# A change to a kernel

A Trainium2 kernel in raw Bass. Each change is traced through the code before it is run; then its result is given, and at the end why.

## The inputs

From the reference program:

~~~python
D_MODEL = 1024
BATCH = 1
SEQ = 512
DEPTH = 2
GRID_W = 64
CTX_LEN = 256
N_MOD = 9
D_FF = 2816
MACARON = 0.5
A_HEADS = 8
QK_NOPE = 64
QK_ROPE = 32
V_DIM = 64
Q_RANK = 384
KV_RANK = 256
A_WIDTH = A_HEADS * V_DIM
ATTN_SCALE = 1.0 / math.sqrt(QK_NOPE + QK_ROPE)
ROPE_BASE = 10000.0
Q_BLOCK = 128
CHUNK = 128
B_GROUPS = 4
B_GROUP_CH = 128
B_WIDTH = B_GROUPS * B_GROUP_CH
OFF_KV = Q_RANK
OFF_KR = Q_RANK + KV_RANK
OFF_B = OFF_KR + QK_ROPE
IN_E = OFF_B + 2 * B_WIDTH
CONV_W = 31
LN_EPS = 1e-5
RMS_EPS = 1e-6
ALPHA = (2 * DEPTH) ** 0.25
BETA = (8 * DEPTH) ** -0.25
N_EVEN = (DEPTH + 1) // 2
N_ODD = DEPTH // 2
_first_inputs = first_inputs
_narrow_inputs = first_inputs
DEPTH_2 = 1
GLA_HEADS = 4
GLA_DK = 128
GLA_DV = 128
GLA_RANK = 16
GLA_TAU = 16.0
GLA_CHUNK = 16
DIL_PATTERNS = ((128, 1), (512, 4), (2048, 16))
DIL_GROUPS = 3
DIL_HEADS = 4
DIL_DH = 128
DIL_BLOCK = 128
N_GROUPS = 4
EXPERTS_PER_GROUP = 8
N_EXPERTS = N_GROUPS * EXPERTS_PER_GROUP
TOP_K = 2
def setup_inputs(seed=0):
    out = dict(first_inputs(seed))
    for name, value in second_inputs(seed + 1).items():
        if name != "x":
            out[name + "_2"] = value
    return out
def setup_inputs(seed=0):
    import zlib
    import numpy as np
    out = dict(_drawn_inputs(seed))
    spreads = {}
    factors = {'gla_out_norm_g_2': 3.579,
     'dil_q_norm_g_2': 8.0,
     'dil_k_norm_g_2': 8.0,
     'b_branch_gate_2': 8.0,
     'b_router_group_2': 6.793,
     'b_router_expert_2': 6.36,
     'norm2_g_2': 2.827}
    for name, (base, spread) in spreads.items():
        noise = np.random.default_rng([zlib.crc32(name.encode()), seed]).standard_normal(out[name].shape)
        drawn = base * np.exp(spread * noise) if base else spread * noise
        out[name] = jnp.asarray(drawn.astype(out[name].dtype))
    for name, factor in factors.items():
        out[name] = (out[name] * factor).astype(out[name].dtype)
    return out
~~~

## The kernel

This version passes the check below. Parts that the changes do not touch are left out, as marked.

~~~python
import math
from contextlib import ExitStack
import concourse.bass as bass
from concourse import mybir
P = 128
ACT = mybir.ActivationFunctionType
ALU = mybir.AluOpType
AXX = mybir.AxisListType.X
F32 = mybir.dt.float32
F32R = mybir.dt.float32r
U32 = mybir.dt.uint32
I32 = mybir.dt.int32
D = 1024
KD = D // P
# ... lines 15 to 19 left out
KF = FF // P
FG = 8
FGS, FREST = KF // FG, KF % FG
# ... lines 23 to 38 left out
EXPERTS = 32
EG = 8
NG = 4
# ... lines 42 to 47 stand in the diff
           ("dil_k_norm_g_2", 3), ("b_branch_gate_2", 16), ("norm2_g_2", 8)]
COLUMN = {}
# ... lines 50 to 56 left out
    def sem(self, name):
        s = self.nc.alloc_semaphore(name)
        self.stage_sems.append(s)
        return s
# ... lines 61 to 64 left out
class Extra:
    def __init__(self, layer, first, count, conds, early=False):
        self.layer, self.first, self.count, self.conds, self.early = layer, first, count, conds, early
FIRST_MOD = 12
MOD_IN_F00 = Extra(0, FIRST_MOD, 8, 2)
MOD_IN_F01 = Extra(1, 0, 4, 1, early=True)
MOD_IN_F10 = Extra(1, 12, 8, 1, early=True)
CH = FG + 4
def extras_of(n, extra):
    if extra is None:
        return [0] * (n + 4)
    steps = n if extra.early and n < FG else n + 3
    each, more = divmod(extra.count, steps)
    return [each + (c < more) for c in range(steps)] + [0] * (n + 4 - steps)
# ... lines 79 to 86 left out
class WeightRing:
    def __init__(self, ring, landed):
        self.ring, self.landed = ring, landed
        self.sections, self.total, self.issued, self.taken, self.entered = [], 0, 0, 0, 0
        self.used = {}
# ... lines 92 to 94 left out
    def _load(self, sp, n, i, r):
        base, per, _, _, source = self.sections[n]
# ... lines 97 to 100 left out
        elif base + per * i + r >= SLOTS:
            before = base + per * i + r - SLOTS
# ... lines 103 to 110 left out
        for n, (base, per, bodies, tail, _) in enumerate(self.sections):
# ... lines 112 to 133 left out
        base, per, bodies, tail, _ = self.sections[self.entered - 1]
# ... lines 135 to 155 left out
def span(at, n):
    return slice(at, at + n) if isinstance(at, int) else bass.ds(at, n)
def sweep(w, cols=256):
# ... lines 159 to 179 left out
    def ffn_plan(l, s, extra=None):
# ... lines 181 to 196 left out
        w.plan(FGS, 0, group(0, FG), per=len(group_loads(FG, extra)))
        w.plan(0, len(group_loads(FREST, extra)), group(FGS, FREST), per=2 * len(group_loads(FG, extra)))
# ... lines 199 to 214 left out
        at = (1 - r % 2) * D + (r // 2) * 256 + i * 512
# ... lines 216 to 241 left out
    for idx in range(first, last):
        x = mod[:, 0:conds, 8 * idx:8 * idx + 8]
        if idx in (1, 4, 7):
            link(dve.tensor_scalar(x, x, 1.0, None, ALU.add))
        if idx in (2, 8):
            link(dve.tensor_scalar(x, x, 0.5, None, ALU.mult))
def load_and_modulate(k, chosen, gate_rows):
    nc, a, W = k.nc, k.a, k.weights
    NT = T0 // P
    with ExitStack() as st:
        sb = lambda n, shape, dt=F32: st.enter_context(nc.sbuf_tensor(n, shape, dt))
# ... lines 253 to 256 left out
        sem = lambda n: k.sem(f"ld_{n}")
        s_x = [sem(f"tokens{i}") for i in range(NT // 2)]
# ... lines 259 to 267 stand in the diff
        cols = half(6)[:, 0:144].rearrange("p (m w) -> p m w", w=2)
        turned = lambda j: half((4, 5, 7)[j % 3])
        FIRST = ("c", "c_ctx")
        COLUMNS = {KD + 1: (0, 6), KD + 2: (6, 11), KD + 3: (11, 16)}
        def x_part(j):
            t, h = divmod(j, 2)
            return k.X[:, 4 * h:4 * h + 4, t * P:(t + 1) * P], turned(j).rearrange("p (a b) -> p a b", a=4)
        @block.sync
        def _(sp):
            for name in FIRST:
                sp.dma_start(vec[COLUMN[name]:COLUMN[name] + KD, 0, :], k.flat[name]).then_inc(s_first, 16)
            sp.dma_start(k.ident[:], a["k_ident"]).then_inc(s_con, 16)
# ... lines 280 to 283 left out
        def _(pool):
            pool.memset(k.ones[:], 1.0).then_inc(s_clear, 1)
# ... lines 286 to 289 left out
            for name, count in VECTORS:
                if name in FIRST:
                    continue
                done = 0
                while done < count:
                    row = COLUMN[name] + done
                    m = min(P - row % P, count - done)
                    pool.dma_start(vec[row % P:row % P + m, row // P, :], k.flat[name][done:done + m, :]).then_inc(s_vec, 16)
# ... lines 298 to 303 stand in the diff
                return pe.transpose(half(6)[:, at:at + P], vec[:, c, :], k.ident[:])
            def turn_tokens(j):
# ... lines 306 to 308 left out
                if j >= 3:
                    pe.wait_ge((s_xa, s_xd)[(j - 3) % 2], (j - 3) // 2 + 1)
                for c in range(4):
                    ins = pe.transpose(turned(j)[:, c * P:(c + 1) * P], rows[:, t, (4 * h + c) * P:(4 * h + c + 1) * P], k.ident[:])
                ins.then_inc(s_xt, 1)
            def product(n):
                for piece in range(2):
# ... lines 316 to 321 left out
                    ins.then_inc(s_done, 1)
            pe.wait_ge(s_con, 16)
            pe.wait_ge(s_first, 32)
            pe.transpose(half(6)[:, 512 - 2 * KD:512], vec[0:2 * KD, 0, :], k.ident[0:2 * KD, 0:2 * KD]).then_inc(s_vt, 1)
# ... lines 326 to 328 left out
            for n in range(FIRST_MOD):
# ... lines 330 to 341 left out
                if n == KD - 1:
                    pe.wait_ge(s_xa, NT)
                    pe.wait_ge(s_xd, NT)
                if n == KD + 1:
                    pe.wait_ge(s_row, 4)
                    pe.wait_ge(s_vc, 2)
                if n in COLUMNS:
                    for m in range(*COLUMNS[n]):
# ... lines 350 to 355 stand in the diff
                raw = W.take(act)
                for at in (0, 1024):
                    if n >= 2:
                        act.wait_ge(s_done, 2 * n - 3 + at // 1024)
                    act.activation(w_hi[:, n % 2, at:at + 1024], raw[:, at:at + 1024], ACT.Copy).then_inc(s_hi, 1)
# ... lines 361 to 363 left out
            act.wait_ge(s_pad, 1)
            act.activation(cond4[:, :, 0:2], k.cond[:].rearrange("p w k -> p k w"), ACT.Copy).then_inc(s_chi, 1)
            for j in range(0, 2 * NT, 2):
                act.wait_ge(s_xt, j + 1)
                act.activation(*x_part(j), ACT.Copy).then_inc(s_xa, 1)
            for n in range(FIRST_MOD):
                chunk_hi(n)
                if n == KD:
                    act.wait_ge(s_done, 2 * KD)
                    for r in (0, 2):
                        act.activation(mrows[:, 512 * r:512 * r + 512], half(r), ACT.Copy).then_inc(s_row, 1)
            act.wait_ge(s_done, 2 * FIRST_MOD)
            act.activation(gate_rows[:, 0:512], half(4), ACT.Copy).then_inc(s_gate, 1)
            act.wait_ge(s_gate, 1)
        @block.vector
        def _(dve):
# ... lines 380 to 398 left out
            for c in range(FIRST_MOD):
# ... lines 400 to 403 left out
                if c == KD:
                    dve.wait_ge(s_done, 2 * KD)
                    for r in (1, 3):
                        dve.tensor_copy(mrows[:, 512 * r:512 * r + 512], half(r)).then_inc(s_row, 1)
                    dve.wait_ge(s_vt, 3)
                    dve.tensor_copy(k.col[:, 512:COL_TILES * P], half(6)[:, 0:COL_TILES * P - 512]).then_inc(s_vc, 1)
            dve.wait_ge(s_cols, len(COLUMNS))
            dve.wait_ge(s_vc, 2)
            finish_modulation(dve, link, k.mod[0], cols, k.b_mod(0), 0, 2, 2)
            dve.wait_ge(s_done, 2 * FIRST_MOD)
            link(dve.tensor_copy(gate_rows[:, 512:1024], half(5)))
def idle_products(k, pe, bank, n):
    for _ in range(n):
        pe.matmul(bank[:, 0:P], k.ident[:], k.ones[:], start=True, stop=True)
def unread(k):
    return k.PS[2][:, 7 * P:]
def split_product(pe, bank, w_hi, w_lo, x_hi, x_lo, halves, start, stop):
    passes = ((w_hi, x_hi), (w_hi, x_lo), (w_lo, x_hi))
    for n, (w, x) in enumerate(passes):
        for at, width in halves:
# ... lines 424 to 429 stand in the diff
    halves = [(0, 512)] + ([(512, T - 512)] if T > 512 else [])
    mod = k.mod[l]
    per = len(group_loads(FG, extra))
    assert per % SLOTS == 0 and FREST >= 4
    with ExitStack() as st:
        sb = lambda n, shape, dt: st.enter_context(nc.sbuf_tensor(f"{name}_{n}", shape, dt))
# ... lines 436 to 439 left out
        sem = lambda n: k.sem(f"{name}_{n}")
        s_hi, s_lo, s_mod, s_xhi, s_xlo, s_tile, s_silu, s_mul, s_fhi, s_flo, s_scaled, s_add = (
# ... lines 442 to 444 left out
        s_acc, s_col, s_ch, s_sum = sem("modulation_sums"), sem("modulation_columns"), sem("chain"), sem("x_sum")
# ... lines 446 to 453 stand in the diff
        CREDIT = 2
# ... lines 455 to 471 left out
        def _(pe):
            def group(i, n):
                for c in range(n + 4):
# ... lines 475 to 479 left out
                    def free(b):
# ... lines 481 to 488 left out
                        elif f >= 2:
                            pe.wait_ge(s_mul, i * FG + (f - 1))
# ... lines 491 to 493 left out
                    if c == 1 and gate:
                        pe.wait_ge(s_gate, 1)
# ... lines 496 to 507 left out
                    else:
                        for b in range(2):
                            free(b)
# ... lines 511 to 531 stand in the diff
                    ins = pe.matmul(cols[:, 8 * (idx + 2) + m, :], rows[0:34, m * P:(m + 1) * P], chosen[0:34, :], start=True, stop=True)
                ins.then_inc(s_gcol, 1)
            idle_products(k, pe, G[0], 6)
# ... lines 535 to 540 stand in the diff
                rows = KD if c < n or c >= CH else n
                raw = W.take_in_loop(act, i, 2 + group_loads(n, extra).index(("ffn", c)) if c > 1 or i else c, per)
                act.activation(w_hi[:, c % 2, 0:rows * 256], raw[:, 0:rows * 256], ACT.Copy).then_inc(s_hi, 1)
            def group(i, n, last=False):
                for c in range(n + 4):
                    if c < n:
                        for b in range(2):
# ... lines 548 to 553 left out
                            else:
                                act.wait_ge(s_mul, i * FG + (f + 1))
# ... lines 556 to 575 left out
        def _(dve):
# ... lines 577 to 582 left out
            def group(i, n, last=False):
                for c in range(n + 4):
                    for b in range(2):
# ... lines 586 to 595 left out
                        elif c % 2:
                            dve.wait_ge(s_silu, i * FG + (f + 1))
                            dve.wait_ge(s_tile, i * (2 * CH) + (2 * c + b + 1))
                            dve.tensor_tensor(tmp[:, b, :], tmp[:, b, :], U[b][:, 0:T], ALU.mult).then_inc(s_mul, 1)
                            dve.wait_ge(s_fhi, i * FG + (f + 1))
                            dve.tensor_tensor(f_lo[:, f, :], tmp[:, b, :], f_hi[:, f, :].bitcast(F32), ALU.subtract).then_inc(s_flo, 1)
                    before = sum(extras_of(n, extra)[:c])
                    for q in range(before, before + extras_of(n, extra)[c]):
                        modulation(i, n, q)
                    if not last or c + 2 < n + 4:
                        chunk_lo(i, c + 2, n)
# ... lines 607 to 623 stand in the diff
                    dve.tensor_tensor(k.X[:, kk, 0:T], k.X[:, kk, 0:T], k.rstd[:, 0:T], ALU.mult).then_inc(s_nrm, 1)
            def modulated(kk):
# ... lines 626 to 646 left out
            if gate:
                dve.wait_ge(s_gcol, 1)
                finish_modulation(dve, lambda ins: chained(dve, s_ch, n, ins), mod, cols, k.b_mod(l), idx + 2, idx + 3, conds)
                dve.sem_inc(s_gate, 1)
            chunk_lo(0, 1, FG)
            dve.wait_ge(s_scaled, 1)
            with dve.Fori(0, FGS) as i:
# ... lines 654 to 660 stand in the diff
STEPS = dict(added=KD, summed=KD - 1, mean=1, centred=KD, squared=KD, acc=KD - 1, var=1, rs=1, root=2, scaled=KD, hi=KD, lo=KD, tiles=KD)
class Ledger:
    def __init__(self, k):
        self.sem = {n: [k.sem(f"norm_{n}{u}") for u in range(2)] for n in STEPS}
        self.chain, self.cols, self.rescaled, self.kept = (k.sem(f"norm_{n}") for n in ("chain", "columns", "rescaled", "kept"))
        self.done = {n: 0 for n in STEPS}
        self.norms, self.n_kept, self.n = 0, 0, [0]
class Boundary:
    def __init__(self, k, st, name, ledger, columns, bufs, operand, keeps=True, **changed):
        sb = lambda n: st.enter_context(k.nc.sbuf_tensor(f"{name}_{n}", [P, KD], F32))
        self.k, self.ledger, self.gain, self.shift, self.source = k, ledger, *columns, k.X
        self.h_hi, self.h_lo = operand
        self.R, self.ssq, self.sq, self.z = bufs
        self.A, self.B, self.AG, self.AB = (sb(n) for n in ("scale", "shift", "alpha_gain", "alpha_shift"))
        self.base = dict(ledger.done)
        for n, count in STEPS.items():
            ledger.done[n] += changed.get(n, count)
        ledger.norms += 1
        self.idle = dict(mean=0, var=0, lo=(0, 0))
        self.nth = ledger.norms
        self.kept_before = ledger.n_kept
        ledger.n_kept += KD if keeps else 0
# ... lines 683 to 693 left out
    def sums(self, u):
# ... lines 695 to 741 left out
        self.inc(dve.tensor_tensor(self.ssq, self.sq[:, 0, :] if kk == 1 else self.ssq, self.sq[:, kk, :], ALU.add), "acc", u)
# ... lines 743 to 759 left out
        at = self.half(u)
# ... lines 761 to 786 left out
class Modulated(Boundary):
    def __init__(self, k, st, name, ledger, l, idx, ln, bufs, operand, bias=None):
        super().__init__(k, st, name, ledger, [k.col[:, COLUMN[n] + ln:COLUMN[n] + ln + KD] for n in ("ln_g", "ln_b")], bufs, operand)
        self.mod, self.idx, self.bias = k.mod[l], idx, bias
    def columns(self, dve):
        link = lambda ins: chained(dve, self.ledger.chain, self.ledger.n, ins)
        j = 24 * self.idx
        shift, scale = self.mod[:, 0, j:j + 8], self.mod[:, 0, j + 8:j + 16]
        dve.tensor_tensor(self.A[:], self.gain, scale, ALU.mult)
        link(dve.tensor_tensor(self.B[:], self.shift, scale, ALU.mult))
        dve.tensor_tensor(self.B[:], self.B[:], shift, ALU.add)
        dve.tensor_scalar(self.AG[:], self.gain, ALPHA, None, ALU.mult)
        link(dve.tensor_scalar(self.AB[:], self.shift, ALPHA, None, ALU.mult))
        if self.bias is not None:
            link(dve.tensor_tensor(self.k.cond2[:], self.bias, self.mod[:, 0, j + 16:j + 24], ALU.mult))
            link(dve.tensor_tensor(self.AB[:], self.AB[:], self.k.cond2[:], ALU.add))
        dve.sem_inc(self.ledger.cols, 1)
class Activated(Boundary):
    def __init__(self, k, st, name, ledger, columns, bufs, operand):
        super().__init__(k, st, name, ledger, columns, bufs, operand, keeps=False, added=0, tiles=0)
        self.source = self.finished = None
# ... lines 808 to 826 left out
    def columns(self, dve):
        dve.sem_inc(self.ledger.cols, 1)
# ... lines 829 to 840 left out
        at = self.half(u)
        self.inc(dve.tensor_tensor(self.h_lo[:, kk, at], self.z[:, kk % 4, :], self.h_hi[:, kk, at].bitcast(F32), ALU.subtract), "lo", u)
class Twice(Boundary):
    def __init__(self, k, st, name, ledger, columns, second_gain, bufs, operand):
        super().__init__(k, st, name, ledger, columns, bufs, operand, squared=2 * KD, var=2, rs=2, root=4, scaled=2 * KD)
        self.second_gain = second_gain
    def columns(self, dve):
        dve.sem_inc(self.ledger.cols, 1)
# ... lines 849 to 882 left out
        at = self.half(u)
# ... lines 884 to 893 left out
class Opening:
    def region(self, w, c):
        return w[:, SLOT * (c % 2):SLOT * (c % 2) + SLOT]
    def pe_head(self, pe, nb, during):
        k = self.k
        for u in range(2):
            for c in range(2):
# ... lines 901 to 906 left out
                for kk in range(KD):
                    nb.wait(pe, "lo", kk + 1, u)
                    for b in range(2):
                        bank = k.PS[2 * c + b][:, 512 * u:512 * u + HALF]
                        ins = split_product(pe, bank, hi[:, kk, b * P:(b + 1) * P], lo[:, kk, b * P:(b + 1) * P],
                                            self.h_hi[:, kk, at], self.h_lo[:, kk, at], [(0, HALF)], kk == 0, kk == KD - 1)
                        if u and kk == KD - 1:
                            ins.then_inc(self.s_tile, 1)
                    during(u, c, kk)
class Ffn(Opening):
    def __init__(self, k, st, name, l, s, idx, extra, bufs, base):
        self.k, self.idx, self.extra, self.base, self.mod = k, idx, extra, base, k.mod[l]
        self.h_hi, self.h_lo, self.f_hi, self.f_lo, self.w_hi, self.w_lo, self.tmp, self.acc = bufs
        self.per = len(group_loads(FG, extra))
        self.A = extra.count if extra else 0
        assert self.per % SLOTS == 0
        sem = lambda n: k.sem(f"{name}_{n}")
        (self.s_hi, self.s_lo, self.s_mod, self.s_xhi, self.s_xlo, self.s_tile, self.s_silu, self.s_mul, self.s_fhi, self.s_flo, self.s_scaled,
         self.s_add) = (sem("weights_hi"), sem("weights_lo"), sem("modulated"), sem("h_hi"), sem("h_lo"), sem("tiles"), sem("silu"),
                        sem("product"), sem("hidden_hi"), sem("hidden_lo"), sem("scaled"), sem("added"))
        self.s_nrm, self.s_xn, self.s_acc, self.s_col, self.s_ch, self.s_sum = (
# ... lines 928 to 933 stand in the diff
        return 2 + group_loads(n, self.extra).index(("ffn", c)) if c > 1 or not isinstance(i, int) or i else c
# ... lines 935 to 943 left out
    def sync(self, sp):
        def used(first, n):
            def of_load(i, r):
                what, at = group_loads(n, self.extra)[r]
                if what == "mod":
                    return self.s_acc, (i + first) * (self.A * KD) + (at + 1) * KD
# ... lines 950 to 973 stand in the diff
        pe.wait_ge(self.s_lo, i * CH + (c + 1))
# ... lines 975 to 978 left out
        def free(b):
# ... lines 980 to 987 left out
            elif f >= 2:
                pe.wait_ge(self.s_mul, i * FG + (f - 1))
# ... lines 990 to 1004 left out
        else:
            for b in range(2):
                free(b)
# ... lines 1008 to 1014 stand in the diff
    def pe_tail(self, pe, nb, during):
        pe.wait_ge(self.s_silu, FGS * FG + FREST)
        for u in range(2):
            for j, t in enumerate(ORDER[u]):
                pe.wait_ge(self.s_lo, FGS * CH + (FREST + t + 1))
                hi, lo = (wide(self.tail_region(w, t), 256, FREST) for w in (self.w_hi, self.w_lo))
                for b in range(2):
# ... lines 1022 to 1025 left out
                    for kk in range(FREST):
                        if u == 0 and x == 0:
                            pe.wait_ge(self.s_flo, FGS * FG + (kk + 1))
# ... lines 1029 to 1033 left out
    def act_hi(self, act, i, c, n):
        rows = KD if c < n or c >= CH else n
        raw = self.raw(act, i, c, n)
        act.activation(self.region(self.w_hi, c)[:, 0:rows * 256], raw[:, 0:rows * 256], ACT.Copy).then_inc(self.s_hi, 1)
# ... lines 1038 to 1083 left out
    def dve_gate(self, dve, i, c, halves=False):
        k = self.k
        for b in range(2):
# ... lines 1087 to 1091 left out
            dve.tensor_tensor(cut, cut, U, ALU.mult).then_inc(self.s_mul, 1)
# ... lines 1093 to 1103 left out
    def dve_modulation(self, dve, i, n, c):
        before = sum(extras_of(n, self.extra)[:c])
        for q in range(before, before + extras_of(n, self.extra)[c]):
# ... lines 1107 to 1115 stand in the diff
                else:
# ... lines 1117 to 1122 stand in the diff
                self.dve_lo(dve, i, 2, n)
                self.dve_modulation(dve, i, n, 0)
# ... lines 1125 to 1135 left out
                if c == n - 1:
                    return
# ... lines 1138 to 1144 stand in the diff
def by_bank(bank):
    return bank[:].rearrange("p (u t) -> p u t", u=2)[:, :, 0:HALF]
def split_halves(x):
    return x.rearrange("p (u t) -> p u t", u=2)
class Projection:
    def __init__(self, k, st, name, source, bufs, base):
        self.k, self.source, self.base = k, source, base
        self.x_hi, self.x_lo, self.w_hi, self.w_lo = bufs
        sem = lambda n: k.sem(f"{name}_{n}")
        self.s_xhi, self.s_xlo, self.s_hi, self.s_lo = sem("x_hi"), sem("x_lo"), sem("weights_hi"), sem("weights_lo")
        self.loads = 4
# ... lines 1156 to 1217 left out
class Convolution(Opening):
    def __init__(self, k, st, name, bufs, base, Y, out, tmp, diag):
        self.k, self.base, self.Y, self.out, self.tmp, self.diag = k, base, Y, out, tmp, diag
        self.h_hi, self.h_lo, self.w_hi, self.w_lo = bufs
        sem = lambda n: k.sem(f"{name}_{n}")
        self.s_hi, self.s_lo, self.s_tile, self.s_gate, self.s_value, self.s_edges = (
            sem("weights_hi"), sem("weights_lo"), sem("tiles"), sem("gates"), sem("values"), sem("edges"))
        self.s_diag, self.s_tap, self.s_acc, self.s_out = sem("diagonals"), sem("taps"), sem("sums"), sem("convolved")
        self.loads = 8
        self.bias, self.wdw, self.bdw = (norm_columns(k, n) for n in ("o_b_pw1", "o_w_dw", "o_b_dw"))
        self.n_acc = 0
        self.first_diag = [sum(ON_PE[:m]) for m in range(KD + 1)]
        self.n_diag = 0
# ... lines 1231 to 1358 left out
class Halves:
    ORDER = ((0, 1, 2, 3), (1, 2, 0, 3))
    def __init__(self, k, st, name, bufs, spare, base):
        self.k, self.base, self.spare = k, base, spare
        self.h_hi, self.h_lo, self.w_hi, self.w_lo = bufs
        sem = lambda n: k.sem(f"{name}_{n}")
        self.s_hi, self.s_lo = ([sem(f"{n}{c}") for c in range(4)] for n in ("weights_hi", "weights_lo"))
        self.loads = 4
        self.order = [[2 * c + b for c in self.ORDER[u] for b in range(2)] for u in range(2)]
# ... lines 1368 to 1372 left out
        at = SLOT * (2, 0, 1)[c]
# ... lines 1374 to 1407 left out
class Gates(Opening):
    def __init__(self, k, st, name, bufs, base, out):
        self.k, self.base, self.out = k, base, out
        self.h_hi, self.h_lo, self.w_hi, self.w_lo = bufs
        sem = lambda n: k.sem(f"{name}_{n}")
        self.s_hi, self.s_lo, self.s_tile, self.s_out = sem("weights_hi"), sem("weights_lo"), sem("tiles"), sem("gates")
        self.loads = 2
# ... lines 1415 to 1442 left out
class Crossing:
    def __init__(self, nb, gate, order, bank, following, first=0, done=None, free=(4, 6), sums=(3, 4, 1), adds=None):
        self.nb, self.gate, self.order, self.bank, self.following, self.first = nb, gate, order, bank, following, first
        self.done, self.free = first if done is None else done, free
        self.mean_at, self.var_tile, self.var_at = sums
        self.adds = adds or dict(mean=[0], centre={4: [1]}, var=[2, 3], sweep={0: [4], 1: [5], 2: [6], 4: [7]})
# ... lines 1449 to 1509 left out
    def dve(self, dve, prepare=lambda: None):
        self.dve_first_half(dve, prepare)
        scale_and_split(dve, self.nb, 0, lambda kk: self.second(dve, self.adds["sweep"].get(kk, ())))
        self.following.dve_lo(dve, 0, 1, FG)
        self.second(dve, self.adds.get("late", ()))
        centre_and_square(dve, self.nb, 1)
        self.nb.dve_rs(dve, 1)
        scale_and_split(dve, self.nb, 1)
# ... lines 1518 to 1577 left out
class Activation(Crossing):
    def __init__(self, nb, following, after):
        self.nb, self.following, self.after, self.order = nb, following, after, [list(range(KD))] * 2
# ... lines 1581 to 1609 left out
    def dve(self, dve):
        nb, after = self.nb, self.after
        nb.dve_last_sum(dve, 0, self.order[0])
        nb.dve_last_sum(dve, 1, self.order[1])
        for kk in range(KD):
            nb.dve_centre(dve, 0, kk)
        nb.dve_rs(dve, 0)
        self.following.chunk_lo(dve, 0)
        scale_and_split(dve, nb, 0)
        self.following.chunk_lo(dve, 2)
        def early(at):
            return lambda kk: [after.dve_add(dve, 0, x) for x in at.get(kk, ())]
        centre_and_square(dve, nb, 1, early({3: (0, 1), 7: (2,)}))
        nb.dve_rs(dve, 1)
        self.following.chunk_lo(dve, 3)
        after.dve_add(dve, 0, 3)
        scale_and_split(dve, nb, 1, early({1: (4,), 5: (5,)}))
ON_PE = (10, 10, 11, 11, 11, 11, 12, 12)
def trunk(k, room, operand, gates):
    nc, W = k.nc, k.weights
    with ExitStack() as st:
        sb = lambda n, shape, dt=F32: st.enter_context(nc.sbuf_tensor(f"trunk_{n}", shape, dt))
        source = room[:, 0:KD * S].rearrange("p (k t) -> p k t", k=KD)
        h_hi, h_lo = operand
        w_hi, w_lo = sb("weights_hi", [P, 3 * SLOT], F32R), sb("weights_lo", [P, 3 * SLOT], F32R)
        tmp, acc = sb("swiglu", [P, 2, S]), sb("modulation_acc", [P, 4, 256])
        norm_bufs = sb("rstd", [P, S]), k.x_sum[:, S:S + HALF], k.X[:, :, S:S + HALF], sb("scaled", [P, 4, HALF])
        ledger = Ledger(k)
        at = [W.taken]
        def base(stage):
            at.append(at[-1] + stage.loads)
            return stage
# ... lines 1642 to 1654 left out
        with ExitStack() as hidden:
            f_hi, f_lo = (hidden.enter_context(nc.sbuf_tensor(f"trunk_{n}", [P, FG, S], F32R)) for n in ("hidden_hi", "hidden_lo"))
        with ExitStack() as convolved:
            conv_out = convolved.enter_context(nc.sbuf_tensor("trunk_convolved", [P, KD, S], F32))
            spare = [convolved.enter_context(nc.sbuf_tensor(f"trunk_spare{i}", [P, SLOT], F32R)) for i in range(2)]
        bufs = (h_hi, h_lo, f_hi, f_lo, w_hi, w_lo, tmp, acc)
        in_bufs = (h_hi, h_lo, w_hi, w_lo)
        out = base(Projection(k, st, "e_out", source, in_bufs, at[-1]))
        one = base(Ffn(k, st, "f01", 0, 1, 2, MOD_IN_F01, bufs, at[-1]))
        two = base(Ffn(k, st, "f10", 1, 0, 0, MOD_IN_F10, bufs, at[-1]))
        conv = base(Convolution(k, st, "c_in", in_bufs, at[-1], room[:].rearrange("p (k t) -> p k t", k=KD), conv_out, tmp,
                                acc[:].rearrange("p a (b c) -> p (a b) c", c=P)))
        back = base(Halves(k, st, "c_out", in_bufs, spare, at[-1]))
        three = base(Ffn(k, st, "f11", 1, 1, 2, None, bufs, at[-1]))
        last = base(Gates(k, st, "g_gates", in_bufs, at[-1], gates))
# ... lines 1670 to 1672 left out
        gate = lambda l, idx: lambda m: k.mod[l][:, 0, 24 * idx + 16 + m:24 * idx + 17 + m]
# ... lines 1674 to 1700 left out
        def _(pe):
# ... lines 1702 to 1705 left out
            def through(stage, over):
                for c in range(2, FG + 4):
                    stage.pe_chunk(pe, 0, FG, c)
                with pe.Fori(1, FGS) as i:
                    stage.pe_group(pe, i, FG)
                for c in range(FREST):
# ... lines 1712 to 1718 stand in the diff
            through(one, to_two)
            through(two, to_conv)
# ... lines 1721 to 1795 left out
def running_sum(dve, k, T, m, wait_tile, done):
# ... lines 1797 to 1799 left out
    before = k.X[:, 0, 0:T] if m == 1 else k.x_sum[:, 0:T]
    dve.tensor_tensor(k.x_sum[:, 0:T], before, k.X[:, m, 0:T], ALU.add).then_inc(done, 1)
class Job:
    def __init__(self, pe, act=None, dve=None, chunk=None):
        self.pe, self.act, self.dve, self.chunk = pe, act, dve, chunk
class InputNorm:
    def __init__(self, k, st, segments, z, squares, idx):
        sb = lambda n, shape: st.enter_context(k.nc.sbuf_tensor(f"n00_{n}", shape, F32))
        self.k, self.segments, self.z, self.idx = k, segments, z, idx
        self.sq, self.ssq, self.R = *squares, sb("rstd", [P, T0])
        self.A, self.B = sb("scale", [P, 2, KD]), sb("shift", [P, 2, KD])
        self.AG, self.AB = sb("alpha_gain", [P, KD]), sb("alpha_shift", [P, KD])
        sem = lambda n: k.sem(f"n00_{n}")
        (self.s_mean, self.s_cen, self.s_sq, self.s_var, self.s_rs, self.s_root, self.s_cols, self.s_z, self.s_rescaled, self.s_chain,
         self.s_acc) = (
            sem("mean"), sem("centred"), sem("squared"), sem("var"), sem("rs"), sem("root"), sem("columns"), sem("scaled"), sem("rescaled"),
            sem("chain"), sem("square_sums"))
        self.mu, self.var = k.PS[0][:, 0:T0], k.PS[1][:, 0:T0]
    BY_DVE = 4
    def steps(self):
# ... lines 1820 to 1823 left out
        for at, n in halves:
# ... lines 1825 to 1849 left out
        for i, (which, at, n, kk) in enumerate(self.steps()):
# ... lines 1851 to 1880 left out
        which, at, n, kk = self.steps()[i]
# ... lines 1882 to 1886 left out
        for i, (which, at, n, kk) in enumerate(self.steps()):
# ... lines 1888 to 1902 left out
class Parts:
    def __init__(self, k, st, name, *sources, width=S, norm=None, ready=None, loaded=None):
        sb = lambda n, shape: st.enter_context(k.nc.sbuf_tensor(f"{name}_{n}", shape, F32R))
        self.width, self.norm = width, norm
        self.w_hi, self.w_lo = sb("w_hi", [P, 2, SLOT]), sb("w_lo", [P, 2, SLOT])
        self.tiles, self.rhs, self.rows, self.cols = [], [], [], []
# ... lines 1909 to 1962 left out
    def token_jobs(self, dve, act=lambda t: None):
        x_hi, x_lo, _ = self.rhs[0]
        chunks = [self.chunk(4, 512) for _ in range(2)]
# ... lines 1966 to 1997 left out
        x_hi, x_lo, at = self.rhs[source]
# ... lines 1999 to 2013 left out
def product_stage(k, name, jobs, used=(), pool=None, dve_first=None, dve_last=None, loads=(), pe_needs_loads=True, parts=None, later_loads=(), tail=None, ahead=0, behind=0):
# ... lines 2015 to 2018 left out
    count = lambda js, j: sum(x <= j for x in js)
    chunks = len(parts.rows) if parts else 0
    last_of = [max(j for j, job in enumerate(jobs) if job.chunk == n) for n in range(chunks)]
    with ExitStack() as st:
        sem = lambda n: k.sem(f"{name}_{n}")
        s = Core()
        s.out, s.act, s.dve, s.chain, s.load, s.pool = (
            sem("products"), sem("act"), sem("dve"), sem("chain"), sem("load"), sem("pool"))
# ... lines 2027 to 2193 left out
        sb = lambda n, shape: st.enter_context(nc.sbuf_tensor(n, shape, F32))
# ... lines 2195 to 2287 left out
        sb = lambda n, shape: outer.enter_context(nc.sbuf_tensor(n, shape, F32))
# ... lines 2289 to 2295 left out
def even_heads(k, QT, KT, V, AB, CQ, CKV, KR, UT, VT, WS, BS, rope, swap, loaded):
    nc, a = k.nc, k.a
    QUAD = HEADS // 2
    with ExitStack() as st:
        sb = lambda n, shape: st.enter_context(nc.sbuf_tensor(n, shape, F32))
# ... lines 2301 to 2312 left out
        def columns(weights, x, segments, kt, at):
            def pe_part(pe, bank, s):
                w = weights(pe)
                for kk in range(kt):
                    for lo, n in segments:
                        ins = pe.matmul(bank[:, lo:lo + n], w[:, kk, at:at + P], x[:, kk, lo:lo + n], start=kk == 0, stop=kk == kt - 1)
                return ins
            return pe_part
# ... lines 2321 to 2371 left out
        turned = len(jobs)
# ... lines 2373 to 2390 left out
def latent_attention(k, QT, KT, V, AB, P_hi, P_lo):
# ... lines 2392 to 2394 left out
    with ExitStack() as st:
        sb = lambda n, shape: st.enter_context(nc.sbuf_tensor(n, shape, F32))
        probs, low_buf = sb("att_probs", [P, 8, T0]), sb("att_low_part", [P, 2, S])
        mx, neg, rs, ri = sb("mx", [P, 8]), sb("neg", [P, 8]), sb("rs", [P, 8]), sb("ri", [P, 8])
        sem = lambda n: k.sem(f"att_{n}")
        s_sc, s_mx, s_nm, s_exp, s_ri, s_pa, s_pd, s_t, s_hi, s_lo, s_pv, s_low, s_o = (
            sem("scores"), sem("max"), sem("negmax"), sem("exp"), sem("rinv"), sem("probs_act"), sem("probs_dve"), sem("turned"),
            sem("turned_hi"), sem("turned_lo"), sem("pv"), sem("low_part"), sem("out"))
        Pr = lambda n: probs[:, 4 * ((n // 4) % 2) + n % 4, :]
        block = st.enter_context(nc.Block())
        T = lambda n: k.PS[2][:, 512 * (n % 2):512 * (n % 2) + 512]
# ... lines 2406 to 2533 left out
def second_block(k, room, out, stop):
    nc = k.nc
    k.h_dram = [nc.dram_tensor(f"normed_input{i}", (P, KD, S), F32R).ap() for i in range(2)]
    with ExitStack() as st:
        R, OG = (room[:, at:at + GH * S].rearrange("p (h t) -> p h t", h=GH) for at in (0, GH * S))
        with ExitStack() as early:
            alibi_room = early.enter_context(nc.sbuf_tensor("alibi_room", [P, 2 * KD * S], F32))
        with ExitStack() as inner:
            operand = [inner.enter_context(nc.sbuf_tensor(f"operand_{n}", [P, KD, S], F32R)) for n in ("hi", "lo")]
# ... lines 2543 to 2569 left out
    def __init__(self, sb):
        N = GH * NCH
        self.one = sb("decay_of_chunk", [P, N])
        self.before = {g: sb(f"decay_before_in_{g}", [P, N]) for g in self.LEVELS}
        self.behind = {g: sb(f"decay_behind_in_{g}", [P, N]) for g in self.LEVELS}
        self.whole = {g: sb(f"decay_of_{g}", [P, N // g]) for g in self.LEVELS}
# ... lines 2576 to 2582 left out
        one = cut(self.one, 2)
# ... lines 2584 to 2603 left out
        sb = lambda n, shape: st.enter_context(nc.sbuf_tensor(n, shape, F32))
# ... lines 2605 to 2691 left out
    def __init__(self, k, OG):
        self.k, self.first, self.OG = k, None, OG
        self.s_sum, self.s_ln, self.s_exp, self.s_gated, self.s_done = (k.sem(f"gs_{n}") for n in ("sums", "logs", "roots", "gated", "scaled"))
# ... lines 2695 to 2715 left out
    def dve(self, dve):
        for t in (ST - 2, ST - 1):
            self.dve_scaled(dve, t)
        dve.wait_ge(self.s_done, ST)
# ... lines 2720 to 2726 left out
        sb = lambda n, shape: st.enter_context(nc.sbuf_tensor(f"gs_{n}", shape, F32))
        KET, AT, SS = sb("k_to_end_turned", [P, ST - 1, S]), sb("att", [P, 3, 2, P]), sb("states", [P, GH, 2, P])
        sq = sb("squares", [P, 2, GH, P])
        tail.first = sb("first_roots", [P, 2, GH, P])
        sem = lambda n: k.sem(f"gs_{n}")
# ... lines 2732 to 2911 left out
def dilated_scores(k, dil, shared, OA):
# ... lines 2913 to 2918 left out
    with ExitStack() as st:
# ... lines 2920 to 2934 left out
        T = lambda j: k.PS[2][:, 512 * (j % 2):512 * (j % 2) + 512]
# ... lines 2936 to 3113 left out
def project_and_route(k, MX, XR, XG, gates, last_gates, pairs, ids, tokens):
# ... lines 3115 to 3117 left out
    with ExitStack() as st:
# ... lines 3119 to 3144 left out
        s_ld, s_lt, s_t, s_ca, s_lg, s_ch, s_act, s_rk, s_rows, s_iota, s_gn, s_slot, s_ids = (
# ... lines 3146 to 3384 left out
def experts(k, XR, XG, pairs, ids, tokens, gates, last_gates, out):
    nc = k.nc
    raw, landed = k.raw, k.raw_landed
    with ExitStack() as st:
# ... lines 3389 to 3397 left out
        s_hi, s_lo, s_mm, s_xt, s_xh, s_xl, s_silu, s_he, s_ht, s_hh, s_hl, s_ya = (
# ... lines 3399 to 3415 left out
        XP, G, U, Y, HP = k.PS[0], k.PS[1][:, 0:512], k.PS[1][:, 512:1024], k.PS[2], k.PS[3][:, 0:512]
# ... lines 3417 to 3725 left out
def build(nc, a, out, stop=None):
# ... lines 3727 to 3737 left out
        if name not in k.flat:
            k.flat[name] = flat(a[name], "o (k p) -> (o k) p")
# ... lines 3740 to 3745 stand in the diff
        k.b_mod = lambda l: k.col[:, COLUMN["b_mod"] + 72 * l:COLUMN["b_mod"] + 72 * l + 72]
        k.cond = sb("cond", [P, 2, KD])
# ... lines 3748 to 3751 left out
        k.PS = [st.enter_context(nc.psum_tensor(f"banks{i}", [P, 1024], F32)) for i in range(4)]
        landed = [st.enter_context(nc.semaphore(f"weights_landed{i}")) for i in range(SLOTS)]
# ... lines 3754 to 3757 left out
        with ExitStack() as first:
            chosen = first.enter_context(nc.sbuf_tensor("ada_chosen", [P, 2], F32))
            gate_rows = first.enter_context(nc.sbuf_tensor("ada_gate_rows", [P, D], F32))
# ... lines 3761 to 3820 left out
~~~

## The check

Each version is built for the chip and then run in the instruction-level simulator with its race detector on. The run must end, and the outputs must be finite and agree with the reference within bounds. A version can fail by a data race, a semaphore race, a deadlock, NaN or inf, wrong values, a read of memory that it has not written, or a refusal by the build. The simulator fills memory that was never written with NaN and refuses most reads of bytes that still belong to an earlier tile.

## Change 1, to the kernel above

~~~diff
--- before.py
+++ after.py
@@ -42,6 +42,7 @@
 DE = 512
 SLOTS = 4
 SLOT = 2048
+BLOCK = 32
 VECTORS = [("c", 8), ("c_ctx", 8), ("b_mod", 144), ("ln_g", 48), ("ln_b", 48), ("e_q_norm", 3), ("e_kv_norm", 2),
            ("o_b_pw1", 16), ("o_w_dw", 8 * TAPS), ("o_b_dw", 8), ("o_ln_g", 8), ("o_ln_b", 8), ("o_b_out", 8),
            ("norm1_g_2", 8), ("b_gla_a_2", 4), ("gla_out_norm_g_2", 1), ("dil_q_norm_g_2", 3),
@@ -259,9 +260,9 @@
         s_con, s_first, s_vec, s_zero, s_clear, s_vt, s_vc, s_silu, s_chi, s_clo = (
             sem("consts"), sem("first_vectors"), sem("vectors"), sem("vector_zeros"), sem("cleared"), sem("vectors_turned"),
             sem("vectors_copied"), sem("silu"), sem("cond_hi"), sem("cond_lo"))
-        s_hi, s_lo, s_done, s_xt, s_xa, s_xd, s_row, s_gate, s_cols, s_ch, s_pad = (
+        s_hi, s_lo, s_done, s_xt, s_xa, s_xd, s_row, s_gate, s_cols, s_ch, s_pad, s_fold = (
             sem("w_hi"), sem("w_lo"), sem("products"), sem("x_turned"), sem("x_copied_act"), sem("x_copied_dve"), sem("mod_rows"),
-            sem("gate_rows"), sem("mod_columns"), sem("chain"), sem("cond_padded"))
+            sem("gate_rows"), sem("mod_columns"), sem("chain"), sem("cond_padded"), sem("fold"))
         block = st.enter_context(nc.Block())
         base = W.taken
         half = lambda r: k.PS[r // 2][:, 512 * (r % 2):512 * (r % 2) + 512]
@@ -298,6 +299,9 @@
                     done += m
                     n += 1
             k.n_vec = n
+            pool.wait_ge(s_con, 16)
+            for i in range(0, P, BLOCK):
+                pool.tensor_copy(k.fold[i:i + BLOCK, :], k.ident[i:i + BLOCK, i:i + BLOCK]).then_inc(s_fold, 1)
         @block.tensor
         def _(pe):
             def turn_vectors(c, at):
@@ -350,6 +354,7 @@
                         ins = pe.matmul(cols[:, m, :], mrows[0:34, m * P:(m + 1) * P], chosen[0:34, :], start=True, stop=True)
                     ins.then_inc(s_cols, 1)
             pe.wait_ge(s_clear, 2)
+            pe.wait_ge(s_fold, P // BLOCK)
         @block.scalar
         def _(act):
             def chunk_hi(n):
@@ -424,6 +429,25 @@
             ins = pe.matmul(bank[:, at:at + width], w, x[:, at:at + width],
                             start=start and n == 0, stop=stop and n == len(passes) - 1)
     return ins
+class ColumnSums:
+    def __init__(self, k, st, sem, name, chunks, conds, spare):
+        self.k, self.conds, self.spare = k, conds, spare
+        self.partial = st.enter_context(k.nc.sbuf_tensor(f"{name}_partial_sums", [P, conds, 2 * chunks, P // BLOCK], F32))
+        self.s_turn, self.s_red = sem("modulation_turned"), sem("modulation_partial_sums")
+    def dve(self, dve, acc, q, done):
+        conds = self.conds
+        for x in range(conds):
+            dve.transpose(self.spare[:, x, :], acc[:, x, :]).then_inc(self.s_turn, 1)
+        for x in range(conds):
+            dve.wait_ge(self.s_turn, done * conds + (x + 1))
+            ins = dve.tensor_reduce(self.partial[:, x, span(2 * q, 2), :], self.spare[:, x, :].rearrange("p (h b c) -> p h b c", h=2, c=BLOCK),
+                                    AXX, ALU.add)
+            ins.then_inc(self.s_red, 1)
+    def pe(self, pe, out, chunks, done):
+        pe.wait_ge(self.s_red, chunks * self.conds)
+        for b in range(P // BLOCK):
+            ins = pe.matmul(out[b * BLOCK:(b + 1) * BLOCK], self.k.fold[:], self.partial[:, :, 0:2 * chunks, b], start=True, stop=True)
+        ins.then_inc(done, 1)
 def ffn_stage(k, name, l, s, idx, segments, extra=None, norm=None, gate=None):
     nc, W = k.nc, k.weights
     T = sum(n for _, _, n in segments)
@@ -446,8 +470,8 @@
         s_gcol, s_gate = sem("gate_columns"), sem("gate_ready")
         A, conds = (extra.count, extra.conds) if extra else (0, 0)
         if extra:
-            slots = 4 // conds
-            acc = sb("modulation_acc", [P, slots, conds, 256], F32)
+            acc, turned = sb("modulation_acc", [P, conds, 256], F32), sb("modulation_turned", [P, conds, 256], F32)
+            sums = ColumnSums(k, st, sem, name, (FGS + 1) * A, conds, turned)
         cols = k.PS[3][:, T0:T0 + 144].rearrange("p (m w) -> p m w", w=2)
         block = st.enter_context(nc.Block())
         G, U, Y = k.PS[0:2], k.PS[2:4], k.PS[0:2]
@@ -511,21 +535,6 @@
                             for kk in range(rows):
                                 ins = step(b, kk)
                             ins.then_inc(s_tile, 1)
-                    if c >= n:
-                        columns(i, n, range(c - 2 if c == n else c - 1, c))
-                    elif c and c % 2 == 0:
-                        pe.wait_ge(s_mul, i * FG + c)
-                        columns(i, n, range(c - 2, c))
-            def columns(i, n, steps):
-                before = sum(extras_of(n, extra)[:steps[0]])
-                for q in range(before, before + sum(extras_of(n, extra)[c] for c in steps)):
-                    pe.wait_ge(s_acc, i * (A * KD * conds) + (q + 1) * KD * conds)
-                    for half in range(2):
-                        j = i * (2 * A) + (2 * (extra.first + q) + half)
-                        for w in range(conds):
-                            out = cols[:, j:j + 1, w] if isinstance(j, int) else cols[:, bass.ds(j, 1), w]
-                            ins = pe.matmul(out, acc[:, q % slots, w, half * P:(half + 1) * P], k.ones[:, 0:1], start=True, stop=True)
-                    ins.then_inc(s_col, 1)
             if gate:
                 chosen, rows = gate
                 for m in range(KD):
@@ -535,6 +544,9 @@
             with pe.Fori(0, FGS) as i:
                 group(i, FG)
             group(FGS, FREST)
+            if extra:
+                first = 2 * extra.first
+                sums.pe(pe, cols[:, first:first + 2 * (FGS + 1) * A, :].rearrange("p m w -> p w m"), (FGS + 1) * A, s_col)
         @block.scalar
         def _(act):
             def chunk_hi(i, c, n):
@@ -607,17 +619,17 @@
             def modulation(i, n, q):
                 w = wide(W.take_in_loop(dve, i, 2 + group_loads(n, extra).index(("mod", q)), per))
                 done = i * (A * KD * conds) + q * KD * conds
-                if q >= slots:
-                    dve.wait_ge(s_col, i * A + (q - slots + 1))
                 for kk in range(KD):
                     for x in range(conds):
-                        out = acc[:, q % slots, x, :]
+                        out = acc[:, x, :]
                         if kk == 0:
                             ins = dve.tensor_scalar(out, w[:, kk, :], k.cond[:, x, kk:kk + 1], None, ALU.mult)
                         else:
                             dve.wait_ge(s_acc, done + ((kk - 1) * conds + x + 1))
                             ins = dve.scalar_tensor_tensor(out, w[:, kk, :], k.cond[:, x, kk:kk + 1], out, ALU.mult, ALU.add)
                         ins.then_inc(s_acc, 1)
+                dve.wait_ge(s_acc, done + KD * conds)
+                sums.dve(dve, acc, i * A + q, i * A + q)
             dve.sem_inc(s_add, CREDIT)
             def scaled(kk):
                 if norm:
@@ -654,7 +666,7 @@
                 group(i, FG)
             group(FGS, FREST, last=True)
             if extra:
-                dve.wait_ge(s_col, (FGS + 1) * A)
+                dve.wait_ge(s_col, 1)
                 finish_modulation(dve, lambda ins: chained(dve, s_ch, n, ins), k.mod[extra.layer], cols, k.b_mod(extra.layer),
                                   extra.first // 4, 9, conds)
         W.skip(2 + FGS * per + len(group_loads(FREST, extra)))
@@ -928,6 +940,8 @@
             sem("x_scaled"), sem("x_normed"), sem("modulation_sums"), sem("modulation_columns"), sem("chain"), sem("x_sum"))
         self.n = [0]
         self.cols = k.PS[3][:, T0:T0 + 144].rearrange("p (m w) -> p m w", w=2)
+        if extra:
+            self.sums = ColumnSums(k, st, sem, name, (FGS + 1) * self.A, 1, self.acc[:, 1:2, :])
         self.loads = 2 + FGS * self.per + len(group_loads(FREST, extra))
     CREDIT = 2
     def ordinal(self, c, i, n):
@@ -950,24 +964,9 @@
                 return self.s_lo, (i + first) * CH + (at + 1)
             return of_load
         self.k.weights.ahead(sp, lambda i, r: (self.s_lo, r + 1), used(0, FG), used(FGS, FREST))
-    def pe_columns(self, pe, i, n, steps):
-        before = sum(extras_of(n, self.extra)[:steps[0]])
-        slots = 4
-        for q in range(before, before + sum(extras_of(n, self.extra)[c] for c in steps)):
-            pe.wait_ge(self.s_acc, i * (self.A * KD) + (q + 1) * KD)
-            for half in range(2):
-                j = i * (2 * self.A) + (2 * (self.extra.first + q) + half)
-                out = self.cols[:, j:j + 1, 0] if isinstance(j, int) else self.cols[:, bass.ds(j, 1), 0]
-                ins = pe.matmul(out, self.acc[:, q % slots, half * P:(half + 1) * P], self.k.ones[:, 0:1], start=True, stop=True)
-            ins.then_inc(self.s_col, 1)
-    def pe_after(self, pe, i, n, c):
-        if not self.extra:
-            return
-        if c >= n:
-            self.pe_columns(pe, i, n, range(c - 2 if c == n else c - 1, c))
-        elif c and c % 2 == 0:
-            pe.wait_ge(self.s_mul, i * FG + c)
-            self.pe_columns(pe, i, n, range(c - 2, c))
+    def pe_columns(self, pe):
+        first, chunks = 2 * self.extra.first, (FGS + 1) * self.A
+        self.sums.pe(pe, self.cols[:, first:first + 2 * chunks, 0:1].rearrange("p m w -> p w m"), chunks, self.s_col)
     def pe_chunk(self, pe, i, n, c, x_ready=None):
         k = self.k
         G, U, Y = k.PS[0:2], k.PS[2:4], k.PS[0:2]
@@ -1008,7 +1007,6 @@
                 for kk in range(rows):
                     ins = step(b, kk)
                 ins.then_inc(self.s_tile, 1)
-        self.pe_after(pe, i, n, c)
     def pe_group(self, pe, i, n, x_ready=None):
         for c in range(n + 4):
             self.pe_chunk(pe, i, n, c, x_ready)
@@ -1107,9 +1105,7 @@
             r = 2 + group_loads(n, self.extra).index(("mod", q))
             w = wide(self.k.weights.landed_at(dve, self.base + r, i, self.per))
             done = i * (self.A * KD) + q * KD
-            if q >= 4:
-                dve.wait_ge(self.s_col, i * self.A + (q - 3))
-            out = self.acc[:, q % 4, :]
+            out = self.acc[:, 0, :]
             for kk in range(KD):
                 if kk == 0:
                     ins = dve.tensor_scalar(out, w[:, kk, :], self.k.cond[:, 0, kk:kk + 1], None, ALU.mult)
@@ -1117,6 +1113,8 @@
                     dve.wait_ge(self.s_acc, done + kk)
                     ins = dve.scalar_tensor_tensor(out, w[:, kk, :], self.k.cond[:, 0, kk:kk + 1], out, ALU.mult, ALU.add)
                 ins.then_inc(self.s_acc, 1)
+            dve.wait_ge(self.s_acc, done + KD)
+            self.sums.dve(dve, self.acc[:, 0:1, :], i * self.A + q, i * self.A + q)
     def dve_group(self, dve, i, n, last=False, first=False, tail=False, between=lambda c: None):
         for c in range(n + 4):
             if first and c == 0:
@@ -1138,7 +1136,7 @@
             elif not last or c + 2 < n + 4:
                 self.dve_lo(dve, i, c + 2, n)
     def dve_finish(self, dve):
-        dve.wait_ge(self.s_col, (FGS + 1) * self.A)
+        dve.wait_ge(self.s_col, 1)
         first = self.extra.first
         finish_modulation(dve, lambda ins: chained(dve, self.s_ch, self.n, ins), self.k.mod[self.extra.layer], self.cols,
                           self.k.b_mod(self.extra.layer), first // 4, (first + 3 * self.A) // 4, 1)
@@ -1712,7 +1710,7 @@
                     stage.pe_chunk(pe, FGS, FREST, c)
                 def in_tail(u, x, kk):
                     if stage.extra and (u, x, kk) == (0, 1, FREST - 1):
-                        stage.pe_columns(pe, FGS, FREST, range(FREST - 2, FREST))
+                        stage.pe_columns(pe)
                     over.pe_in_tail(pe, u, x, kk)
                 stage.pe_tail(pe, over.nb, in_tail)
                 over.pe_head(pe)
@@ -3740,6 +3738,7 @@
     with ExitStack() as st:
         sb = lambda n, shape, dt=F32: st.enter_context(nc.sbuf_tensor(n, shape, dt))
         k.ident, k.ones = sb("ident", [P, P]), sb("ones", [P, P])
+        k.fold = sb("fold", [P, BLOCK])
         k.rms_eps = sb("rms_eps", [P, 1])
         k.col = sb("col", [P, COL_TILES * P])
         k.mod = [sb(f"mod{l}", [P, 2, 72]) for l in range(2)]
~~~

### Trace

**1. The hunks, in order.**
- A constant `BLOCK = 32`.
- `load_and_modulate`: a semaphore `s_fold`, four Pool copies from `k.ident` to `k.fold`, and a PE wait for 4.
- A class `ColumnSums`: buffer `partial`, semaphores `s_turn` and `s_red`, DVE transposes and reduces, and four PE matmuls.
- `ffn_stage`: `acc` becomes `[P, conds, 256]`, and `turned` and `sums` are added. The per-chunk `columns` matmuls and the `s_col` wait inside `modulation` go, one `sums.pe` comes at the end, and the final `s_col` wait becomes 1.
- `Ffn`: `self.sums` is built with `st`, with `self.acc[:, 1:2, :]` as spare. `pe_after` goes, and `pe_columns` is called once, in the tail.
- `build`: `k.fold`, `[P, 32]` fp32.

**2. Fold matrix.** Pool waits `s_con` for 16, the increment of the `k_ident` load. The copies at i = 0, 32, 64, 96 each take a diagonal 32×32 block, so `fold[p, j]` is 1 where p mod 32 = j. They make four increments, and `pe.wait_ge(s_fold, P // BLOCK)` asks for 4. The operands are SBUF tensors, legal for GpSimd, and each copy reads and writes the same partitions. Closed by that wait.

**3. Is the arithmetic right?** The Trainium skill's VectorE page says a DVE transpose works on independent 32×32 blocks. So `spare[32a+i, 32b+j] = acc[32a+j, 32b+i]`. The reduce over c gives `partial[32a+i, 2q+h, b]`, the sum over partition block a for column 128h+32b+i. The matmul with `fold` sums over a and places column 32b+i on partition 32b+i. This is the old ones-product. M = 32 at partitions 0, 32, 64, 96 is a set of legal column tiles. Closed by `out[b * BLOCK:(b + 1) * BLOCK]`.

**4. Shapes and indices.** KF = 2816/128 = 22, FGS = 2, FREST = 6, so there are three groups.
- F00: A = 8, chunks 24, 48 columns from 24 to 72, conds 2. Moving operand `[P, 2, 48]`, output `[32, 2, 48]` after the rearrange.
- F01: A = 4, 24 columns from 0, conds 1.
- F10: A = 8, columns 24 to 72, conds 1.

All fit in 144 slots, and the output lies in bank 7 alone (offset T0 = 768). Closed.

**5. Counts.** `s_turn`: chunk `done` adds `conds`, and the waits are `done*conds + x + 1`. At F00 the last is 23·2+2 = 48, matching 48 increments. `s_red` reaches 48, 12 and 48, and PE waits for `chunks * self.conds`, the same. `s_col` gets one increment, on the last of four in-order matmuls, and DVE waits for 1. No deadlock appears: DVE no longer waits for PE inside a modulation, and PE's single wait falls after the work it needs.

**6. Does removing the `s_mul` waits expose bank 7?** `U[1]` is in PS[3], whose second bank holds `cols`. The old wait kept PE from writing while DVE read U. In F00 the new matmuls come after `group(FGS, FREST)`, whose Y chunks consume hidden tiles produced after the U reads. In the trunk, `pe_tail` reads every f after `s_flo`, before `in_tail` runs at kk = 5. `start=True` clears no open U group there. Closed as far as printed lines show; the bank use of `pe_in_tail` is left out.

**7. `acc` and `spare` reuse.** `dve.wait_ge(s_acc, done + KD * conds)` precedes the transpose, and `s_turn` is awaited before the reduce and therefore before the next q rewrites `acc`. The next transpose writes `spare` behind the next chunk's `s_acc` wait, whose count is raised by DVE instructions issued after the reduce, so it covers the reduce. Closed by the `s_turn` wait for `acc` and the `s_acc` wait for `spare`.

**8. Where does `partial` live in each stage?** In `ffn_stage`, `st` is the stage's own stack and the other buffers are its siblings: no overlap. In `trunk` the order is different:
- `with ExitStack() as hidden:` allocates `f_hi, f_lo`, each `[P, 8, 512]` fp32r, 16 KiB per partition; then the block ends and the space is released.
- `with ExitStack() as convolved:` allocates `conv_out` and the spares over the same space, and also ends.
- Only afterwards come `one = base(Ffn(k, st, "f01", ...))` and `two = base(Ffn(k, st, "f10", ...))`.

The handles stay in use after release; this is a deliberate alias between hidden and convolved. Printed `Ffn` lines before the change allocate only semaphores. Now `ColumnSums` enters `sbuf_tensor` on `st` inside the constructor, after both releases. The released space is free to it. With first-free stack placement F01's partials take bytes 0–383 of `f_hi` and F10's take 384–1151, both inside `f_hi[:, 0, :]` (2048 bytes).

Could omitted lines place something else there first? Lines 1642–1654 come before the hidden allocation, and lines 1670–1672 after the constructors, so no omitted line of `trunk` stands between.

**9. Do the aliased accesses conflict?** F10, group of n = 8: `extras_of` gives steps 11, so one modulation at each of c = 0..7. For c = 7 the DVE performs the gates, issues `f_lo` with `s_flo`, then runs modulation q = 7, whose reduce writes `partial`, then `dve_lo` for chunk 9. PE's chunk 8 needs `s_lo` for chunk 8, issued while DVE was at c = 6, plus hidden tiles signalled by `s_flo` before that modulation. So PE reads `f_hi[:, 0, :]` as a matmul operand while DVE writes bytes of it, and no printed wait orders the pair.

Within F01 modulations run at c = 0..3, while ACT writes `f_hi[:, 0]` after the first product, at c = 1. The reduce at c = 2 or 3 then overwrites hidden values, and the next group's `f_hi` overwrites earlier partial sums. Several of those pairs are ordered through `s_fhi` and the bank-free waits, so they corrupt values without a race. The final matmul would also read hidden values as sums. All bytes are finite, so NaN is not the first sign.

**10. Space.** F00 grows by 1536 bytes for partials (4 KiB of `acc` becomes 2 + 2 KiB), and `fold` by 128. The total cannot be formed from printed lines; the growth is small.

**11. Weighing.** The arithmetic, counts and bank order hold. The fault is `partial` of the two trunk FFNs, allocated in space that `f_hi` still uses. Values are wrong on any schedule, but the check compares outputs only at the end, and the race detector meets the unordered DVE write against PE's read of `f_hi` during the trunk. The forecast is a data race in SBUF, with wrong values as the second candidate.

Verdict before the run: it fails with a data race (chance of passing: 6 in 100).

### Result

The version read memory that it had not written, or went out of bounds.

~~~text
RuntimeError: Attempt to read data for sbuf tensor trunk_hidden_hi (id: 104) accessed memory that's potentially conflicting with
  - f01_partial_sums (line 435, 
~~~

## Trying a fix

Step 8 found this fault: `f01_partial_sums`, allocated at the message's line 435 in `ColumnSums`, lies in released `trunk_hidden_hi` bytes that are still read. The partial sums need storage outside `hidden`. `acc[:, 3, :]` is idle since the change, and 192 of its 256 columns suffice.

~~~diff
--- before.py
+++ after.py
@@ -433,5 +433,6 @@
     def __init__(self, k, st, sem, name, chunks, conds, spare):
         self.k, self.conds, self.spare = k, conds, spare
-        self.partial = st.enter_context(k.nc.sbuf_tensor(f"{name}_partial_sums", [P, conds, 2 * chunks, P // BLOCK], F32))
+        size = conds * 2 * chunks * (P // BLOCK)
+        self.partial = st[:, 0:size].rearrange("p (w m b) -> p w m b", w=conds, b=P // BLOCK)
         self.s_turn, self.s_red = sem("modulation_turned"), sem("modulation_partial_sums")
     def dve(self, dve, acc, q, done):
@@ -472,5 +473,6 @@
         if extra:
             acc, turned = sb("modulation_acc", [P, conds, 256], F32), sb("modulation_turned", [P, conds, 256], F32)
-            sums = ColumnSums(k, st, sem, name, (FGS + 1) * A, conds, turned)
+            partial = sb("partial_sums", [P, conds * 2 * (FGS + 1) * A * (P // BLOCK)], F32)
+            sums = ColumnSums(k, partial, sem, name, (FGS + 1) * A, conds, turned)
         cols = k.PS[3][:, T0:T0 + 144].rearrange("p (m w) -> p m w", w=2)
         block = st.enter_context(nc.Block())
@@ -942,5 +944,5 @@
         self.cols = k.PS[3][:, T0:T0 + 144].rearrange("p (m w) -> p m w", w=2)
         if extra:
-            self.sums = ColumnSums(k, st, sem, name, (FGS + 1) * self.A, 1, self.acc[:, 1:2, :])
+            self.sums = ColumnSums(k, self.acc[:, 3, :], sem, name, (FGS + 1) * self.A, 1, self.acc[:, 1:2, :])
         self.loads = 2 + FGS * self.per + len(group_loads(FREST, extra))
     CREDIT = 2
~~~

`ColumnSums` now takes its storage as second argument: F00 keeps its own buffer, while F01 uses 96 and F10 192 columns of slot 3. Slots 0 and 1 hold accumulator and transpose, so nothing overlaps and no space is added. PE reads slot 3 in F10's tail, as the old code did. Remaining risks are F10's first reduce against F01's final read, likely ordered by `dve_finish`, the convolution's `diag` in the same bytes, and a left-out wait. Chance of passing: 80 in 100.

The patched version passed the check.

The run confirms that the overlap with `trunk_hidden_hi` was the fault and that slot 3 of `acc` serves both trunk FFNs; the patched version was not run on a chip. The patch cures it, adds no wait and gives up no part of the change. "likely ordered by `dve_finish`" is a guess at left-out lines, which the run did not contradict. Slot 3 is not idle throughout the trunk, since the convolution's `diag` is a view of all of `acc`; that the uses of it are ordered against the partial sums also rests on left-out lines and on this run. No further place to mend shows in the printed lines.

## Why change 1 failed

The rule is the check's own: most reads of bytes that belong to another tile are refused, ordered or not. Before the change the FFN's column sums went from `acc`, allocated ahead of `hidden`, straight to PSUM, and needed no tile of their own. A chip would be harmed too (not run): by the code, hidden values and partial sums overwrite each other and both are used.

The trace in hindsight. Step 8 found the cause and step 9 the overwriting; the forecast failed in step 11, in "the check compares outputs only at the end, and the race detector meets the unordered DVE write". The outputs are compared, but that and the race detector are not all of the check: as printed it also refuses most reads of bytes that belong to another tile, with no need for a race. Step 9 had already noted of F01 that "several of those pairs are ordered" and "corrupt values without a race"; such an ordered read is what that check refuses.

The race argument in step 9 was built on F10 at c = 7, yet `through(one, to_two)` runs F01 first, and F01's modulations fall at c = 0..3. Ranking by what is met first would have put the F01 read ahead. Whether the F10 pair races was not run. The patched version has neither overlap.

The sizes in step 8 hold. Step 5 miscounts F10: with `conds` 1 its `s_red` reaches 24 × 1 = 24, not 48, so the three totals are 48, 12 and 24. PE waits there for `chunks * self.conds`, also 24, so the finding of no deadlock is not affected.

To carry over. When a helper starts to allocate inside a constructor, check whether it runs after a stack that owns still-used buffers has closed. If it does, the first read of an old handle in overwritten bytes usually fails as a foreign-tile read, even where waits order it, since the check refuses most such reads.
